# A change to a kernel

A Trainium2 kernel in Tile for eight cores. Each change is traced through the code before it is run; then its result is given, and at the end why.

## The inputs

From the reference program:

~~~python
D_MODEL = 1024
BATCH = 1
SEQ = 512
DEPTH = 2
GRID_W = 64
CTX_LEN = 256
HEAD_DIM = 64
MIX_HALF = D_MODEL // 2
N_MOD = 9
D_FF = ((8 * D_MODEL // 3 + 127) // 128) * 128
EPS = 1e-6
ROPE_THETA = 10000.0
NEG = -1e30
N_EVEN = (DEPTH + 1) // 2
N_ODD = DEPTH // 2
A_HEADS = MIX_HALF // HEAD_DIM
A_KV_HEADS = A_HEADS // 4
WINDOW = 128
A_BLOCK = 128
A_W = A_HEADS * HEAD_DIM
A_KV = A_KV_HEADS * HEAD_DIM
B_GROUPS = MIX_HALF // HEAD_DIM
B_CHUNK = 128
B_W = B_GROUPS * HEAD_DIM
EVEN_SPLIT = [A_W, A_W + A_KV, A_W + 2 * A_KV, A_W + 2 * A_KV + B_W]
EVEN_IN = A_W + 2 * A_KV + 2 * B_W
EVEN_MIX = A_W + B_W
POOL_WINDOWS = (2, 4, 8, 16)
C_GROUPS = len(POOL_WINDOWS)
C_W = MIX_HALF
C_GROUP_W = C_W // C_GROUPS
D_HEADS = MIX_HALF // HEAD_DIM
D_W = D_HEADS * HEAD_DIM
NA_ROWS = 8
NA_COLS = 16
ODD_SPLIT = [C_W, C_W + D_W, C_W + 2 * D_W]
ODD_IN = C_W + 3 * D_W
ODD_MIX = C_W + D_W
kernel_name = 'hybrid_dit_prefix_trunk'
_drawn_inputs = setup_float32
def setup_float32(seed: int = 0) -> dict:
    key = jax.random.key(0)
    ks = jax.random.split(key, 24)
    f32 = jnp.float32
    def nrm(k, shape, sd):
        return jax.random.normal(k, shape, f32) * sd
    d = D_MODEL
    return {
        'x': nrm(ks[0], (BATCH, SEQ, d), 1.0),
        'c': nrm(ks[1], (BATCH, d), 1.0),
        'ctx': nrm(ks[2], (BATCH, CTX_LEN, d), 1.0),
        'c_ctx': nrm(ks[3], (d,), 1.0),
        'ada_w': nrm(ks[4], (DEPTH, d, N_MOD * d), 0.5 * d ** -0.5),
        'ada_b': nrm(ks[5], (DEPTH, N_MOD * d), 0.02),
        'norm_g': 1.0 + nrm(ks[6], (DEPTH, 3, d), 0.05),
        'ffn_w_gu': nrm(ks[7], (DEPTH, 2, d, 2 * D_FF), d ** -0.5),
        'ffn_w_down': nrm(ks[8], (DEPTH, 2, D_FF, d), D_FF ** -0.5),
        'ev_w_in': nrm(ks[9], (N_EVEN, d, EVEN_IN), d ** -0.5),
        'ev_w_out': nrm(ks[10], (N_EVEN, EVEN_MIX, d), EVEN_MIX ** -0.5),
        'a_q_gain': 1.0 + nrm(ks[11], (N_EVEN, HEAD_DIM), 0.05),
        'a_k_gain': 1.0 + nrm(ks[12], (N_EVEN, HEAD_DIM), 0.05),
        'a_sink': nrm(ks[13], (N_EVEN, A_HEADS), 0.5),
        'b_v_gain': 1.0 + nrm(ks[14], (N_EVEN, B_W), 0.05),
        'b_ws': nrm(ks[15], (N_EVEN, B_GROUPS, B_CHUNK, B_CHUNK), B_CHUNK ** -0.5),
        'b_bias': 1.0 + nrm(ks[16], (N_EVEN, B_GROUPS, B_CHUNK), 0.1),
        'od_w_in': nrm(ks[17], (N_ODD, d, ODD_IN), d ** -0.5),
        'od_w_out': nrm(ks[18], (N_ODD, ODD_MIX, d), ODD_MIX ** -0.5),
        'c_w_pool': nrm(ks[19], (N_ODD, C_GROUPS, C_GROUP_W, C_GROUP_W), C_GROUP_W ** -0.5),
        'c_scale': 1.0 + nrm(ks[20], (N_ODD, C_W), 0.1),
        'd_q_gain': 1.0 + nrm(ks[21], (N_ODD, HEAD_DIM), 0.05),
        'd_k_gain': 1.0 + nrm(ks[22], (N_ODD, HEAD_DIM), 0.05),
        'd_rpb': nrm(ks[23], (N_ODD, D_HEADS, 2 * NA_ROWS - 1, 2 * NA_COLS - 1), 0.5),
    }
def setup_float32(seed=0):
    import zlib
    import numpy as np
    out = dict(_drawn_inputs(seed))
    spreads = {}
    factors = {'ctx': 3.138,
     'a_q_gain': 8.0,
     'a_k_gain': 8.0,
     'a_sink': 8.0,
     'b_v_gain': 8.0,
     'b_bias': 3.708,
     'c_scale': 3.056,
     'd_q_gain': 8.0,
     'd_k_gain': 8.0,
     'd_rpb': 8.0}
    for name, (base, spread) in spreads.items():
        noise = np.random.default_rng([zlib.crc32(name.encode()), seed]).standard_normal(out[name].shape)
        drawn = base * np.exp(spread * noise) if base else spread * noise
        out[name] = jnp.asarray(drawn.astype(out[name].dtype))
    for name, factor in factors.items():
        out[name] = (out[name] * factor).astype(out[name].dtype)
    return out
def setup_inputs():
    return {k: jnp.asarray(v).astype(jnp.bfloat16) for k, v in setup_float32(0).items()}
~~~

## The kernel

This version passes the check below. Parts that the changes do not touch are left out, as marked.

~~~python
import numpy as np
import ml_dtypes
from concourse import mybir
import concourse.bass as bass
from concourse.masks import make_identity
BF = mybir.dt.bfloat16
F32 = mybir.dt.float32
I32 = mybir.dt.int32
AF = mybir.ActivationFunctionType
OP = mybir.AluOpType
AX = mybir.AxisListType
ALL = ("core_a", "core_b", "hbm")
GROUPS = [list(range(8))]
EPS = 1e-6
GELU_C = 0.7978845608028654
def input_shard_spec():
    return {
        "ffn_w_down": (None, None, ALL, None),
        "b_v_gain": (None, ALL),
        "b_ws": (None, ALL, None, None),
        "b_bias": (None, ALL, None),
        "a_sink": (None, ALL),
        "c_w_pool": (None, ("core_a", "core_b"), "hbm", None),
        "c_scale": (None, ("core_a", "core_b")),
        "d_rpb": (None, ALL, None, None),
    }
def _rope_tables():
    t = np.arange(512)
    m = 16
    inv = 1.0 / (10000.0 ** (np.arange(m, dtype=np.float32) / m))
    ar = (t // 64).astype(np.float32)[:, None] * inv[None]
    ac = (t % 64).astype(np.float32)[:, None] * inv[None]
    cosv = np.concatenate([np.cos(ar), np.cos(ar), np.cos(ac), np.cos(ac)], 1)
    sinv = np.concatenate([-np.sin(ar), np.sin(ar), -np.sin(ac), np.sin(ac)], 1)
    both = np.stack([cosv, sinv], 1).reshape(4, 128, 2, 64).transpose(1, 2, 0, 3)
    return np.ascontiguousarray(both).astype(np.float32)
def _window_masks():
    i = np.arange(128)[:, None]
    j = np.arange(128)[None, :]
    prev = np.where(j >= i, 0.0, -1e30)
    nxt = np.where(j <= i, 0.0, -1e30)
    return np.stack([prev, nxt], 1).astype(ml_dtypes.bfloat16)
def _col_mask():
    c = np.arange(64)
    qs = np.clip(c - 8, 0, 48)
    kc = np.arange(64)[None, :]
    ok = (kc >= qs[:, None]) & (kc < qs[:, None] + 16)
    m = np.where(ok, 0.0, -1e30).astype(np.float32)
    return np.concatenate([m, m], 0).astype(ml_dtypes.bfloat16)
def _pool_mats():
    t = np.arange(512)
    out = np.zeros((4, 512, 512), np.float32)
    for g, w in enumerate((2, 4, 8, 16)):
        lo = np.clip(t - w // 2, 0, 512)
        hi = np.clip(t + w - w // 2, 0, 512)
        for q in range(512):
            out[g, lo[q]:hi[q], q] = 1.0 / (hi[q] - lo[q])
            out[g, q, q] -= 1.0
    out = out.reshape(4, 4, 128, 512).transpose(0, 2, 1, 3)
    return np.ascontiguousarray(out).astype(ml_dtypes.bfloat16)
LN2 = float(np.log(2.0))
C_, P_, Q_ = (0, 0, 32), (1, 32, 32), (2, 64, 32)
FFN_AT = ("start", "g0", "g1", "g2", "part", "d3", "d7")
class K:
    def __init__(self, tc, ins, outs):
        self.tc, self.nc, self.ins, self.out = tc, tc.nc, ins, outs[0]
    def run(self):
        tc = self.tc
        with (
            tc.sbuf_pool(name="cst", bufs=1) as self.cst,
            tc.sbuf_pool(name="wts", bufs=1) as self.wts,
            tc.sbuf_pool(name="wk", bufs=2) as self.wk,
            tc.sbuf_pool(name="xc", bufs=1) as self.xc,
            tc.psum_pool(name="psA", bufs=4) as self.psA,
            tc.psum_pool(name="psB", bufs=2) as self.psB,
            tc.manual_schedule(),
        ):
            self.body()
    def ps(self):
        return self.psA.tile([128, 512], F32, name="ps", tag="ps")
    def warm(self, t, n):
        for _ in range(n):
            self.nc.tensor.matmul(t[:, 0:512], self.ident[:], self.ident[:].unsqueeze(1).to_broadcast([128, 4, 128]),
                                  start=True, stop=True, skip_group_check=True)
        return t
    def big(self):
        return self.psB.tile([128, 1024], F32, name="big", tag="big")
    def load(self, out, in_):
        return self.nc.sync.dma_start(out=out, in_=in_)
    def dep(self, a, b):
        self.tc.add_manual_dep(a.ins, b.ins.name,
                               mybir.DependencyInfo(mybir.DependencyClass.Sync, mybir.DependencyReason.DATA), reason="pace")
    def wload(self, out, in_):
        d = self.nc.sync.dma_start(out=out, in_=in_)
        if len(self.wq) >= self.pace:
            self.dep(d, self.wq[-self.pace])
        self.wq.append(d)
        return d
    def rsqrt(self, v, n, tag):
        nc, wk = self.nc, self.wk
        V = nc.vector
        new = lambda s: wk.tile([128, n], F32, name="rq", tag=tag + s)
        y, t, u, w, o = [new(c) for c in "ytuwo"]
        nc.scalar.activation(y[:], v.bitcast(I32), AF.Exp, scale=-0.5 * LN2 / 2 ** 23, bias=self.seedb[:])
        V.scalar_tensor_tensor(t[:], y[:], 1 / 0.375 ** 2, y[:], OP.mult, OP.mult)
        V.tensor_tensor(u[:], t[:], v, OP.mult)
        V.scalar_tensor_tensor(w[:], u[:], -10.0 / 3, u[:], OP.add, OP.mult)
        V.scalar_tensor_tensor(o[:], w[:], 5.0, y[:], OP.add, OP.mult)
        return o
    def rsqrt_few(self, src, n, tag, scale, eps=EPS):
        v = self.wk.tile([128, n], F32, name="rv", tag=tag + "v")
        self.nc.gpsimd.tensor_scalar(v[:], src, scale, eps, OP.mult, OP.add)
        o = self.wk.tile([128, n], F32, name="ro", tag=tag + "o")
        self.nc.gpsimd.tensor_tensor(o[:], v[:], self.mhalf[:, 0:n], OP.pow)
        return o
    def setup(self):
        nc, cst, ins = self.nc, self.cst, self.ins
        cc = cst.tile([16, 128], BF, name="cc")
        nc.scalar.preload_act_table(AF.Exp)
        self.load(cc[0:8], ins["c"][0].rearrange("(k p) -> k p", p=128))
        self.load(cc[8:16], ins["c_ctx"][:].rearrange("(k p) -> k p", p=128))
        self.pid = pid = nc.sync.partition_id()
        apid = nc.scalar.partition_id()
        self.hin = hin = cst.tile([96, 1024], BF, name="hin")
        nc.scalar.dma_start(out=hin[0:32], in_=ins["ctx"][0].rearrange("(b q i) f -> q b i f", b=2, q=8)[bass.ds(apid, 1)].rearrange("o b i f -> (o b) i f"))
        nc.scalar.dma_start(out=hin[32:96], in_=ins["x"][0].rearrange("(b q i) f -> q b i f", b=4, q=8)[bass.ds(apid, 1)].rearrange("o b i f -> (o b) i f"))
        self.load_ada(0, [0])
        self.gin = gin = cst.tile([48, 128], BF, name="gin")
        nc.scalar.dma_start(out=gin[:], in_=ins["norm_g"].rearrange("l j (k p) -> (l j k) p", p=128))
        self.ident = cst.tile([128, 128], BF, name="ident")
        make_identity(nc, self.ident[:])
        self.seedb = cst.tile([128, 1], F32, name="seedb")
        nc.vector.memset(self.seedb[:], float(0.5 * LN2 * (127 - 0.043) + np.log(0.375)))
        self.ones_n = cst.tile([128, 128], BF, name="ones_n")
        nc.vector.memset(self.ones_n[:], 1.0 / 1024)
        self.one2 = cst.tile([1, 2], BF, name="one2")
        nc.vector.memset(self.one2[:], 1.0)
        self.mhalf = cst.tile([128, 4], F32, name="mhalf")
        nc.vector.memset(self.mhalf[:], -0.5)
        self.one1 = cst.tile([1, 128], BF, name="one1")
        nc.vector.memset(self.one1[:], 1.0)
        self.epsr = cst.tile([1, 2, 96], BF, name="epsr")
        hi = float(np.float32(EPS).astype(ml_dtypes.bfloat16))
        for i, e in enumerate((hi, EPS - hi)):
            nc.vector.memset(self.epsr[:, i], e)
        self.flip = cst.tile([128, 128], BF, name="flip")
        nc.gpsimd.memset(self.flip[:], 0.0)
        nc.gpsimd.affine_select(out=self.flip[:], in_=self.flip[:], compare_op=OP.not_equal, fill=1.0, base=-127,
                                pattern=[[1, 128]], channel_multiplier=1)
        th = cst.tile([16, 128], F32, name="th")
        nc.scalar.activation(th[:], cc[:], AF.Tanh, scale=0.5)
        nc.vector.tensor_scalar(th[:], th[:], 0.5, 0.5, OP.mult, OP.add)
        s2 = cst.tile([16, 128], BF, name="s2")
        nc.vector.tensor_tensor(s2[:], th[:], cc[:], OP.mult)
        pb = self.ps()[:].bitcast(BF)
        nc.tensor.transpose(pb[:, 0:16], s2[:], self.ident[0:16, 0:16])
        self.sc = cst.tile([128, 16], BF, name="sc")
        nc.vector.tensor_copy(self.sc[:], pb[:, 0:16])
    def setup_h(self):
        nc, cst = self.nc, self.cst
        self.h = cst.tile([128, 8, 96], F32, name="h")
        self.sq0 = self.wk.tile([128, 8, 96], BF, name="sq0", tag="sq0", bufs=1)
# ... lines 163 to 172 left out
        self.gT = cst.tile([128, 48], F32, name="gT")
        nc.vector.tensor_copy(self.gT[:], pb[:, 0:48])
    def load_ada(self, l, gs):
        ins = self.ins
        for g in gs:
            w = 256 if g < 4 else 128
            t = self.wk.tile([128, 8, 256], BF, name="awt", tag="awt", bufs=5)
            c0 = 2048 * g
            for k in (0, 4):
                self.wload(t[:, k:k + 4, 0:w], ins["ada_w"][l].rearrange("(k p) f -> p k f", p=128)[:, k:k + 4, bass.ds(self.pid * w + c0, w)])
            b = self.wk.tile([1, 256], BF, name="abt", tag="abt", bufs=5)
            self.load(b[:, 0:w], ins["ada_b"][l:l + 1, bass.ds(self.pid * w + c0, w)])
            self.awt[l, g] = t
            self.ab[l, g] = b
    def mods(self, l, gs, nm):
        for _ in self.mods_in(l, gs, nm):
            pass
        self.mods_send(nm)
    def mods_in(self, l, gs, nm):
        nc = self.nc
        n = sum(4 if g < 4 else 2 for g in gs)
        mine = self.cst.tile([128, n], F32, name="mm" + nm)
# ... lines 195 to 211 left out
    def mods_send(self, nm):
        l, gs, offs, mine = self.mod_src[nm]
        n = sum(4 if g < 4 else 2 for g in gs)
        every = self.cst.tile([128, 8, n], F32, name="me" + nm)
        with self.tc.collective(replica_groups=GROUPS, shared_outs=[every[:]], sems=1, stream="M") as cc:
            i = cc.remote_dma_broadcast_einops(every[:], mine[:], remote_sem=cc.sems[0], repeat="R p f -> S p R f")
            cc.wait_inc(cc.sems[0], i, acquire=[every[:]])
        self.mod_src[nm] = (l, gs, offs, every)
    def mods_use(self, nm):
        nc = self.nc
        l, gs, offs, every = self.mod_src[nm]
        for g in gs:
            for v in ([2 * g, 2 * g + 1] if g < 4 else [8]):
                mv = self.cst.tile([128, 8, 2], F32, name="mv%s_%d" % (nm, v))
                if g < 4:
                    src = every[:, 4 * (v % 2):4 * (v % 2) + 4, offs[g]:offs[g] + 4].rearrange("p r (a s) -> p r a s", s=2)
                    dst = mv[:].rearrange("p (r a) s -> p r a s", a=2)
                else:
                    src, dst = every[:, :, offs[g]:offs[g] + 2], mv[:]
                j = v % 3
                sub = v // 3
                if j == 1:
                    gs_ = self.gT[:, (l * 3 + sub) * 8:(l * 3 + sub) * 8 + 8]
                    if g < 4:
                        gs_ = gs_.rearrange("p (r a) -> p r a", a=2).unsqueeze(3).to_broadcast([128, 4, 2, 2])
                    else:
                        gs_ = gs_.unsqueeze(2).to_broadcast([128, 8, 2])
                    nc.vector.scalar_tensor_tensor(dst, src, 1.0, gs_, OP.add, OP.mult)
                elif j == 2 and sub != 1:
                    nc.vector.tensor_scalar(dst, src, 0.25, None, OP.mult)
                else:
                    nc.vector.tensor_copy(dst, src)
                self.E[l, v] = mv
    def mv(self, l, v, mb):
        s = 1 if mb[0] == 0 else 0
        return self.E[l, v][:, :, s:s + 1]
    def block(self, ags=(), a2as=(), more=()):
        outs = []
        self.sem = {}
        for sub, mb in ags:
            m, c0, n = mb
            shape = [128, 8, 8, n] if sub != 1 else [128, n // 16, 8, 128]
            za = self.za[m] = self.xc.tile(shape, BF, name="za", tag="za%d" % m)
            self.sem["g", m] = len(outs)
            outs.append(za[:])
        for mb in a2as:
            m, c0, n = mb
            for hh in range(2):
                got = self.got[m, hh] = self.xc.tile([128, 8, 4, n], BF, name="got", tag="got%d_%d" % (m, hh))
                self.send[m, hh] = self.xc.tile([128, 8, 4, n], BF, name="send", tag="send%d_%d" % (m, hh))
                self.sem["a", m, hh] = len(outs)
                outs.append(got[:])
        for key, t in more:
            self.sem[key] = len(outs)
            outs.append(t)
        return self.tc.collective(replica_groups=GROUPS, shared_outs=outs, sems=len(outs), stream="S")
# ... lines 268 to 279 left out
        cc.wait_inc(sem, i, acquire=[za[:]])
    def a2a_send(self, cc, mb, hh):
        m, c0, n = mb
        got, send = self.got[m, hh], self.send[m, hh]
        sem = cc.sems[self.sem["a", m, hh]]
        i = cc.remote_dma_broadcast_einops(got[:].rearrange("p r k t -> p r (k t)"), send[:].rearrange("p r k t -> p r (k t)"),
                                           remote_sem=sem, rearrange="R p S f -> S p R f")
        cc.wait_inc(sem, i, acquire=[got[:]])
    def n_sq(self, mb, hh):
        m, c0, n = mb
        if hh == 0:
            self.sq[m] = self.wk.tile([128, 8, 32], BF, name="sq", tag="sq", bufs=3)
        k = slice(4 * hh, 4 * hh + 4)
        self.nc.scalar.activation(self.sq[m][:, k, :], self.h[:, k, c0:c0 + n], AF.Square)
    def n_ha(self, l, sub, mb):
        m, c0, n = mb
        ha = self.ha[m] = self.wk.tile([128, 8, 32], F32, name="ha", tag="ha", bufs=3)
        self.nc.gpsimd.tensor_tensor(ha[:], self.h[:, :, c0:c0 + n], self.mv(l, 3 * sub + 1, mb).to_broadcast([128, 8, n]), OP.mult)
    def eps_in(self, p, n):
        for i in range(2):
            self.nc.tensor.matmul(p[:, 0:n], self.one1[:], self.epsr[:, i, 0:n], start=(i == 0), stop=False)
    def n_ss(self, mb, big=False, hot=0):
        nc = self.nc
        m, c0, n = mb
        p = self.warm(self.big() if big else self.ps(), hot)
        self.eps_in(p, n)
        for k in range(8):
            nc.tensor.matmul(p[:, 0:n], self.ones_n[:], self.sq[m][:, k, :], start=False, stop=(k == 7))
        self.ssp[m] = p
    def n_rs(self, mb):
        m, c0, n = mb
        self.rs[m] = self.rsqrt(self.ssp[m][:, 0:n], 32, "n")
    def n_z(self, l, sub, mb):
# ... lines 313 to 316 left out
        if sub != 1:
            z = self.wk.tile([128, 8, n], BF, name="z", tag="z%d" % m, bufs=1)
            nc.vector.tensor_tensor(z[:], ha[:], self.mv(l, 3 * sub, mb).to_broadcast([128, 8, n]), OP.add)
        else:
            z = self.wk.tile([128, n // 16, 8, 16], BF, name="z", tag="z%d" % m, bufs=1)
# ... lines 322 to 324 left out
    def tree(self, mb, hh):
        nc, wk = self.nc, self.wk
        m, c0, n = mb
        w = 4 * n
        g = self.got[m, hh][:].rearrange("p r k t -> p r (k t)")
        a = wk.tile([128, 4, w], BF, name="ra", tag="ra")
        nc.vector.tensor_tensor(a[:], g[:, 0:4], g[:, 4:8], OP.add)
        b = wk.tile([128, 2, w], BF, name="rb", tag="rb")
        nc.vector.tensor_tensor(b[:], a[:, 0:2], a[:, 2:4], OP.add)
        c = wk.tile([128, 4, n], F32, name="rc", tag="rc")
        nc.vector.tensor_tensor(c[:].rearrange("p k t -> p (k t)"), b[:, 0], b[:, 1], OP.add)
        return c
    def reduce(self, mb, hh):
        m, c0, n = mb
        c = self.tree(mb, hh)
        hs = self.h[:, 4 * hh:4 * hh + 4, c0:c0 + n]
        self.nc.vector.tensor_tensor(hs, hs, c[:], OP.add)
    def R_pe(self, mb, norm=True, hs=(0, 1)):
        m, c0, n = mb
        for hh in hs:
            g = self.got[m, hh]
            p = self.ps()
            for r in range(8):
                self.nc.tensor.matmul(p[:, 0:4 * n], self.ident[:], g[:, r].rearrange("p k t -> p (k t)"), start=(r == 0), stop=(r == 7))
            hs_ = self.h[:, 4 * hh:4 * hh + 4, c0:c0 + n]
            self.nc.vector.tensor_tensor(hs_, hs_, p[:, 0:4 * n].rearrange("p (k t) -> p k t", t=n), OP.add)
            if norm:
                self.n_sq(mb, hh)
    def R(self, mb, norm=True, hs=(0, 1)):
        for hh in hs:
            self.reduce(mb, hh)
            if norm:
                self.n_sq(mb, hh)
    def N(self, l, sub, mb):
        self.n_ha(l, sub, mb)
        self.n_ss(mb)
        self.N2(l, sub, mb)
    def N2(self, l, sub, mb):
        self.n_rs(mb)
        self.n_z(l, sub, mb)
        self.ag_send(self.cc, sub, mb)
    def load_gu(self, l, f):
        i = 2 * l + f
        wg = self.wts.tile([128, 8, 704], BF, name="wg%d" % i, tag="wg", bufs=3)
        src = self.ins["ffn_w_gu"][l, f].rearrange("(k p) f -> p k f", p=128)
        for k in (0, 4):
            for u in range(2):
                self.wload(wg[:, k:k + 4, 352 * u:352 * u + 352], src[:, k:k + 4, bass.ds(self.pid * 352 + 2816 * u, 352)])
        self.Wg[l, f] = wg
    def load_down(self, l, f, after=None):
        i = 2 * l + f
        wd = self.wts.tile([128, 3, 1024], BF, name="wd%d" % i, tag="wd", bufs=3)
        d = self.ins["ffn_w_down"][l, f]
        w = self.wload(wd[:, 0, :], d[0:128])
        if after is not None:
            self.dep(w, after)
        self.wload(wd[:, 1, :], d[128:256])
        self.wload(wd[0:96, 2, :], d[256:352])
        self.Wd[l, f] = wd
# ... lines 384 to 396 left out
    def ffn(self, l, f, mb, hooks=None, ags=(), late=False, inside=False, hot=0):
        nc, wk = self.nc, self.wk
        m, c0, n = mb
        T = 8 * n
        hooks = hooks or {}
        assert all(k in FFN_AT for k in hooks)
        def at(pt):
            for fn in hooks.get(pt, ()):
                fn()
        zall = self.za[m]
        wg = self.Wg[l, f]
        act = [wk.tile([128, 256], BF, name="act", tag="act%d" % i) for i in range(3)]
        def up():
            at("start")
            for mt in range(3):
# ... lines 412 to 417 left out
                e = wk.tile([128, 256], F32, name="eg", tag="eg")
# ... lines 419 to 425 left out
            def part(d, mts):
                for mt in mts:
                    if mt == 0 and (d % 2 == 0 or d == 7):
                        pt = self.ps()
                        ps[d] = pt[:, 0:T]
                        if d < 6:
                            ps[d + 1] = pt[:, T:2 * T]
                    mm = 128 if mt < 2 else 96
                    nc.tensor.matmul(ps[d], wd[0:mm, mt, 128 * d:128 * d + 128], act[mt][0:mm],
                                     start=(mt == 0 and (d % 2 == 0 or d == 7)), stop=(mt == 2), skip_group_check=True)
# ... lines 436 to 457 left out
    def attn_S(self, b, keys, mask):
        nc, wk = self.nc, self.wk
# ... lines 460 to 481 left out
        w = o
        if self.sink is not None:
            nc.tensor.matmul(s[:, o:o + 1], self.one1[:], self.sink[:], start=True, stop=True, skip_group_check=True)
            w = o + 1
        nm = wk.tile([128, 1], F32, name="nmax", tag="nmax", bufs=4)
        nc.vector.tensor_reduce(nm[:], s[:, 0:w], AX.X, OP.max, negate=True)
        pr = wk.tile([128, 776], BF, name="prob", tag="prob", bufs=3)
        sm = wk.tile([128, 1], F32, name="psum", tag="psum", bufs=4)
        nc.scalar.activation(pr[:, 0:w], s[:, 0:w], AF.Exp, bias=nm[:], accum_out=sm[:])
        return pr, sm
    def attn_T(self, st, nk, hot=0):
        nc, wk = self.nc, self.wk
        pr, sm = st
        ptb = self.warm(self.ps(), hot)[:].bitcast(BF)
        for j in range(nk):
            nc.tensor.transpose(ptb[:, 128 * j:128 * j + 128], pr[:, 128 * j:128 * j + 128], self.ident[:])
        pT = wk.tile([128, 768], BF, name="probT", tag="probT", bufs=3)
        w = 128 * (nk // 2) if nk == 6 else 0
        if w:
            nc.vector.tensor_copy(pT[:, 0:w], ptb[:, 0:w])
        nc.scalar.copy(pT[:, w:128 * nk], ptb[:, w:128 * nk])
        rc = wk.tile([128, 1], F32, name="prec", tag="prec", bufs=4)
        nc.vector.reciprocal(rc[:], sm[:])
        return pT, rc
    def attn_V(self, st, keys, out):
        nc = self.nc
        pT, rc = st
        o = self.ps()
        for j, kb in enumerate(keys):
            nc.tensor.matmul(o[:, 0:64], pT[:, 128 * j:128 * j + 128], self.v[kb], start=(j == 0), stop=(j == len(keys) - 1))
        nc.vector.tensor_scalar(out, o[:, 0:64], rc[:], None, OP.mult)
    def attn(self, todo, hot=(0, 0)):
        n = len(todo)
        st, tt = {}, {}
        def S(i):
            st[i] = self.attn_S(*todo[i][:3])
        def T(i):
            tt[i] = self.attn_T(st[i], len(todo[i][1]), hot[min(i, 1)])
        def V(i):
            self.attn_V(tt[i], todo[i][1], todo[i][3])
        for i in range(n + 2):
            if i < n:
                S(i)
            if 0 <= i - 2 < n:
                V(i - 2)
            if 0 <= i - 1 < n:
                T(i - 1)
            yield
    def out_proj(self, l, mb, mixT, wo):
        nc = self.nc
        for d in range(8):
            p = self.ps()
            nc.tensor.matmul(p[:, 0:256], wo[:, 128 * d:128 * d + 128], mixT[:], start=True, stop=True)
            self.copy_out(l, 1, mb, d, p, d % 2)
            if d % 4 == 3:
                self.a2a_send(self.cc, mb, d // 4)
    def heads_T(self, mb, qr, need_q=True, hot=0):
        nc = self.nc
        m = mb[0]
        pb = self.warm(self.ps(), hot)[:].bitcast(BF)
        for a in ((1, 0) if need_q else (1,)):
            for j in range(2):
                o = 256 * a + 128 * j
                nc.tensor.transpose(pb[0:64, o:o + 128], qr[:, j, a], self.ident[:])
        k = self.kTm[m] = self.xc.tile([64, 256], BF, name="kT", tag="kT%d" % m)
        nc.scalar.copy(k[:], pb[0:64, 256:512])
        if need_q:
            q = self.xc.tile([64, 256], BF, name="qT", tag="qT%d" % m)
            nc.vector.tensor_copy(q[:], pb[0:64, 0:256])
        for j in range(2):
            self.kT[2 * m + j] = k[:, 128 * j:128 * j + 128]
            if need_q:
                self.qT[2 * m + j] = q[:, 128 * j:128 * j + 128]
    def load_even(self):
        nc, cst, ins, pid = self.nc, self.cst, self.ins, self.pid
        w = ins["ev_w_in"][0].rearrange("(k p) f -> p k f", p=128)
        self.wev = self.wts.tile([128, 8, 320], BF, name="wev", tag="wmix")
# ... lines 559 to 561 left out
        self.gb = cst.tile([128, 3, 64], BF, name="gb")
# ... lines 563 to 565 left out
        self.snk = cst.tile([1, 1], BF, name="snk")
        self.load(self.snk[:], ins["a_sink"][0:1])
        self.bia = cst.tile([128, 1], BF, name="bia")
        self.load(self.bia[:], ins["b_bias"][0].rearrange("o i -> i o"))
        self.wsn = cst.tile([128, 128], BF, name="wsn")
        self.load(self.wsn[:], ins["b_ws"][0, 0])
        self.wmask = cst.tile([128, 2, 128], BF, name="wmask")
        self.load(self.wmask[:], nc.inline_tensor(_window_masks(), name="wmask_c")[:])
        self.rope = cst.tile([128, 2, 4, 64], F32, name="rope")
        self.wload(self.rope[:], nc.inline_tensor(_rope_tables(), name="rope_c")[:])
        self.woe = self.wts.tile([128, 1024], BF, name="woe", tag="wo", bufs=2)
        self.wload(self.woe[0:64], ins["ev_w_out"][0, bass.ds(pid * 64, 64)])
        self.wload(self.woe[64:128], ins["ev_w_out"][0, bass.ds(pid * 64 + 512, 64)])
    def setup_even(self):
        nc, cst = self.nc, self.cst
        gb, rope = self.gb, self.rope
        V = nc.vector
        self.gq = cst.tile([128, 2, 64], F32, name="gq")
        V.tensor_scalar(self.gq[:, 0], gb[:, 0], 0.125, None, OP.mult)
        V.tensor_copy(self.gq[:, 1], gb[:, 1])
        self.gv = cst.tile([128, 64], F32, name="gv")
        V.tensor_copy(self.gv[:], gb[:, 2])
        self.gbias = cst.tile([128, 1], F32, name="gbias")
        V.tensor_scalar(self.gbias[:], self.bia[:], 0.5, None, OP.mult)
        pb = self.ps()[:].bitcast(BF)
        nc.tensor.transpose(pb[:, 0:128], self.wsn[:], self.ident[:])
        self.wsT = cst.tile([128, 128], BF, name="wsT")
        nc.scalar.mul(self.wsT[:], pb[:, 0:128], 0.5)
    def setup_rope(self):
        nc, cst, rope = self.nc, self.cst, self.rope
        V = nc.vector
        self.ropeC = cst.tile([128, 4, 2, 64], F32, name="ropeC")
        self.ropeS = cst.tile([128, 4, 2, 64], F32, name="ropeS")
        gsw = cst.tile([128, 2, 64], F32, name="gsw")
        g4 = self.gq[:].rearrange("p q (a b i) -> p (q a) b i", a=2, b=2)
        s4 = gsw[:].rearrange("p q (a b i) -> p (q a) b i", a=2, b=2)
        for b in range(2):
            V.tensor_copy(s4[:, :, b], g4[:, :, 1 - b])
        for out, i, g in ((self.ropeC, 0, self.gq), (self.ropeS, 1, gsw)):
            V.tensor_tensor(out[:], rope[:, i].unsqueeze(2).to_broadcast([128, 4, 2, 64]),
                            g[:].unsqueeze(1).to_broadcast([128, 4, 2, 64]), OP.mult)
    def even_part(self, mb, hot=0):
        nc, xc, wk = self.nc, self.xc, self.wk
        V = nc.vector
        m = mb[0]
        z = self.za[m]
        pt = self.big()
        p = pt[:].rearrange("p (j f) -> p j f", j=2)
        for j in range(2):
            for k in range(8):
                nc.tensor.matmul(p[:, j, 0:320], z[:, j, k], self.wev[:, k, :], start=(k == 0), stop=(k == 7))
            yield
        qk4 = p[:, :, 0:128].rearrange("p j (a d) -> p j a d", a=2)
        sq = wk.tile([128, 2, 2, 64], F32, name="sq2", tag="qsq")
        nc.scalar.activation(sq[:], qk4, AF.Square)
        uv = wk.tile([128, 2, 2, 64], F32, name="uv", tag="uv", bufs=3)
        nc.scalar.copy(uv[:].rearrange("p j a d -> p j (a d)"), p[:, :, 192:320])
        v = xc.tile([128, 2, 64], BF, name="v", tag="v%d" % m)
        nc.scalar.copy(v[:], p[:, :, 128:192])
        self.v[2 * m], self.v[2 * m + 1] = v[:, 0], v[:, 1]
        rp = wk.tile([128, 2, 128], F32, name="rp", tag="rp")
        ss = wk.tile([128, 4], F32, name="ss2", tag="qss")
        sums = lambda: V.tensor_reduce(ss[:], sq[:].rearrange("p j a d -> p (j a) d"), AX.X, OP.add)
        if m:
            x0 = 2 * m - 2
            fl = lambda t: t[:, x0:x0 + 2].rearrange("p t a d -> p t (a d)")
            sums()
            V.tensor_tensor(rp[:], p[:, :, 0:128], fl(self.ropeC), OP.mult)
            t2 = wk.tile([128, 2, 128], F32, name="rt2", tag="rt2")
            g = lambda t: t.rearrange("p j (g b i) -> p j g b i", b=2, i=16)
            for b in range(2):
                V.tensor_tensor(g(t2[:])[:, :, :, b], g(p[:, :, 0:128])[:, :, :, 1 - b], g(fl(self.ropeS))[:, :, :, b], OP.mult)
        else:
            V.tensor_tensor(rp[:], p[:, :, 0:128], self.gq[:].rearrange("p a d -> p (a d)").unsqueeze(1).to_broadcast([128, 2, 128]), OP.mult)
            sums()
        rs = self.rsqrt_few(ss[:], 4, "q", 1.0 / 64)
        if m:
            V.tensor_tensor(rp[:], rp[:], t2[:], OP.add)
        yield
        qr = wk.tile([128, 2, 2, 64], BF, name="qr", tag="qr")
        V.tensor_tensor(qr[:].rearrange("p j a d -> p (j a) d"), rp[:].rearrange("p j (a d) -> p (j a) d", a=2),
                        rs[:].unsqueeze(2).to_broadcast([128, 4, 64]), OP.mult)
        yield
        self.heads_T(mb, qr, True, hot)
        self.uv[m] = uv
        yield
    def gmlp(self, mb):
        nc, wk = self.nc, self.wk
        V = nc.vector
        m = mb[0]
        uv = self.uv[m]
        x2 = wk.tile([128, 2, 2, 64], F32, name="x2", tag="x2")
        fl = lambda t: t[:].rearrange("p j a d -> p (j a d)")
        nc.scalar.activation(x2[:], uv[:], AF.Square)
        V.scalar_tensor_tensor(fl(x2), fl(x2), 1.0 / 0.044715, fl(uv), OP.add, OP.mult)
        nc.scalar.activation(x2[:], x2[:], AF.Tanh, scale=GELU_C * 0.044715)
        yield
        gl = wk.tile([128, 2, 2, 64], F32, name="gl", tag="gl")
        V.scalar_tensor_tensor(fl(gl), fl(x2), 1.0, fl(uv), OP.add, OP.mult)
        vv = wk.tile([128, 2, 64], F32, name="vv", tag="vv")
        sq = wk.tile([128, 2, 64], F32, name="sq2", tag="gsq")
        nc.scalar.activation(sq[:], gl[:, :, 1], AF.Square)
        nc.gpsimd.tensor_tensor(vv[:], gl[:, :, 1], self.gv[:].unsqueeze(1).to_broadcast([128, 2, 64]), OP.mult)
        yield
        ss = wk.tile([128, 2], F32, name="ss2", tag="gss")
        V.tensor_reduce(ss[:], sq[:], AX.X, OP.add)
        rv = self.rsqrt_few(ss[:], 2, "g", 1.0 / 64, 4 * EPS)
        yield
        vb = wk.tile([128, 2, 64], BF, name="vb", tag="vb")
        V.tensor_tensor(vb[:], vv[:], rv[:].unsqueeze(2).to_broadcast([128, 2, 64]), OP.mult)
        pm = self.warm(self.ps(), 2 if m else 0)
        nc.tensor.matmul(pm[:, 0:128], self.wsT[:], vb[:].rearrange("p t d -> p (t d)"), start=True, stop=True)
        yield
        V.scalar_tensor_tensor(self.cat[m][:, :, 1], pm[:, 0:128].rearrange("p (t d) -> p t d", t=2), self.gbias[:], gl[:, :, 0], OP.add, OP.mult)
        yield
    def even_out(self, l, mb, hot=0):
        nc = self.nc
        m = mb[0]
        pb = self.warm(self.ps(), hot)[:].bitcast(BF)
        for j in range(2):
            nc.tensor.transpose(pb[:, 128 * j:128 * j + 128], self.cat[m][:, j].rearrange("p a d -> p (a d)"), self.ident[:])
        mixT = self.wk.tile([128, 256], BF, name="mixT", tag="mixT")
        nc.vector.tensor_copy(mixT[:], pb[:, 0:256])
        self.out_proj(l, mb, mixT, self.woe)
    def even_item(self, b):
        mask = lambda b, kb: None if b < 2 or kb < 2 or kb == b else self.wmask[:, 0 if kb < b else 1]
        keys = [0, 1] if b < 2 else [0, 1] + list(range(max(2, b - 1), min(5, b + 1) + 1))
        return b, keys, mask, self.cat[b // 2][:, b % 2, 0]
    def load_odd(self):
        nc, cst, ins, pid = self.nc, self.cst, self.ins, self.pid
        self.woo = self.wts.tile([128, 1024], BF, name="woo", tag="wo", bufs=2)
        self.wload(self.woo[0:64], ins["od_w_out"][0, bass.ds(pid * 64 + 512, 64)])
        self.wog = self.wts.tile([128, 1024], BF, name="wog")
        self.wload(self.wog[:], ins["od_w_out"][0, bass.ds((pid // 2) * 128, 128)])
        self.wp = cst.tile([64, 128], BF, name="wp")
        self.load(self.wp[:], ins["c_w_pool"][0, 0])
        self.csc = cst.tile([128, 1], BF, name="csc")
        self.load(self.csc[:], ins["c_scale"][:].rearrange("o i -> i o"))
        self.gb2 = cst.tile([128, 2, 64], BF, name="gb2")
        self.load(self.gb2[:, 0], ins["d_q_gain"][0:1].to_broadcast([128, 64]))
        self.load(self.gb2[:, 1], ins["d_k_gain"][0:1].to_broadcast([128, 64]))
        rp = nc.dram_tensor("rpb_pad", [576], BF)
        rb = cst.tile([1, 576], BF, name="rb")
# ... lines 709 to 711 left out
        self.rrun = cst.tile([128, 468], BF, name="rrun")
        self.load(self.rrun[:], bass.AP(rp[:].tensor, 0, [[31, 2], [1, 64], [1, 468]]))
        self.cm = cst.tile([128, 64], BF, name="cm")
        self.load(self.cm[:], nc.inline_tensor(_col_mask(), name="cmask_c")[:])
    def load_od_in(self):
        ins, pid = self.ins, self.pid
        w = ins["od_w_in"][0].rearrange("(k p) f -> p k f", p=128)
        self.wod = self.wts.tile([128, 8, 256], BF, name="wod", tag="wmix")
        for i, c0 in enumerate((512, 0, 1024, 1536)):
            self.wload(self.wod[:, :, 64 * i:64 * i + 64], w[:, :, bass.ds(pid * 64 + c0, 64)])
        self.pm = self.cst.tile([128, 4, 512], BF, name="pm")
        src = self.nc.inline_tensor(_pool_mats(), name="pool_c")[bass.ds(pid // 2, 1)].rearrange("o p t f -> (o p) t f")
        for t in (0, 2):
            self.wload(self.pm[:, t:t + 2], src[:, t:t + 2])
    def setup_gd(self):
        cst, V = self.cst, self.nc.vector
        self.gd = cst.tile([128, 2, 64], F32, name="gd")
        V.tensor_scalar(self.gd[:, 0], self.gb2[:, 0], 0.125, None, OP.mult)
        V.tensor_copy(self.gd[:, 1], self.gb2[:, 1])
        self.c32 = cst.tile([128, 1], F32, name="c32")
        V.tensor_copy(self.c32[:], self.csc[:])
    def setup_odd(self, part):
        nc, cst = self.nc, self.cst
        V = nc.vector
        c32 = self.c32
        if part == 1:
            pb = self.ps()[:].bitcast(BF)
            nc.tensor.transpose(pb[:, 0:64], self.wp[:], self.ident[0:64, 0:64])
            self.wpT = cst.tile([128, 64], BF, name="wpT")
            nc.scalar.activation(self.wpT[:], pb[:, 0:64], AF.Copy, scale=c32[:])
            return
        if part == 2:
            for hh in range(2):
                p = self.ps()
                nc.tensor.matmul(p[64:128, :], self.wpT[:], self.wog[:, 512 * hh:512 * hh + 512], start=True, stop=True)
                nc.scalar.copy(self.woo[64:128, 512 * hh:512 * hh + 512], p[64:128, :])
            return
        self.tab = cst.tile([128, 14, 64], BF, name="tab")
        r = self.rrun[:]
        for hh in range(2):
            p = self.ps()
            src = bass.AP(r.tensor, r.offset + 217 * hh, [list(r.ap[0]), [31, 7], [1, 64]])
            nc.tensor.matmul(p[:, 0:448], self.flip[:], src, start=True, stop=False)
            nc.tensor.matmul(p[:, 0:448], self.ident[:], self.cm[:].unsqueeze(1).to_broadcast([128, 7, 64]), start=False, stop=True)
            nc.scalar.copy(self.tab[:, 7 * hh:7 * hh + 7], p[:, 0:448].rearrange("p (r c) -> p r c", c=64))
    def odd_part(self, mb, hot=(0, 0)):
        nc, xc, wk = self.nc, self.xc, self.wk
        V = nc.vector
# ... lines 760 to 763 left out
        c0 = 0 if m else 128
        self.warm(pt, hot[0])
        for j in range(2):
            for k in range(8):
                nc.tensor.matmul(p[:, j, c0:256], z[:, j, k], self.wod[:, k, c0:], start=(k == 0), stop=(k == 7))
            yield
        a0 = 0 if m else 1
        na = 2 - a0
        src = p[:, :, 0:256].rearrange("p j (a x d) -> p j a x d", a=2, x=2)[:, :, a0:, 0]
        sq = wk.tile([128, 2, 2, 64], F32, name="sq2", tag="qsq")
        nc.scalar.activation(sq[:, :, 0:na], src, AF.Square)
        v = xc.tile([128, 2, 64], BF, name="v", tag="v%d" % m)
        nc.scalar.copy(v[:], p[:, :, 192:256])
        self.v[2 * m], self.v[2 * m + 1] = v[:, 0], v[:, 1]
        if m:
            xp = xc.tile([128, 2, 64], BF, name="xp", tag="xp%d" % m)
            nc.scalar.copy(xp[:], p[:, :, 64:128])
            self.xp[2 * m], self.xp[2 * m + 1] = xp[:, 0], xp[:, 1]
        rp = wk.tile([128, 2, 2, 64], F32, name="rp", tag="rp")
        ss = wk.tile([128, 2, 2], F32, name="ss2", tag="qss")
        V.tensor_reduce(ss[:, :, a0:], sq[:, :, 0:na], AX.X, OP.add)
        V.tensor_tensor(rp[:, :, a0:], src, self.gd[:, a0:].unsqueeze(1).to_broadcast([128, 2, na, 64]), OP.mult)
        if m == 0:
            V.memset(ss[:, :, 0:1], 64.0)
        rs = self.rsqrt_few(ss[:].rearrange("p j a -> p (j a)"), 4, "q", 1.0 / 64)
        yield
        qr = wk.tile([128, 2, 2, 64], BF, name="qr", tag="qr")
        V.tensor_tensor(qr[:, :, a0:], rp[:, :, a0:],
                        rs[:].rearrange("p (j a) -> p j a", a=2)[:, :, a0:].unsqueeze(3).to_broadcast([128, 2, na, 64]), OP.mult)
        yield
        self.heads_T(mb, qr, m != 0, hot[1])
        yield
    def pool(self):
        nc = self.nc
        p = self.warm(self.ps(), 5)
        for b in range(2, 6):
            nc.tensor.matmul(p[64:128, :], self.xp[b], self.pm[:, b - 2], start=(b == 2), stop=(b == 5))
        for i in range(2):
            self.mixT[i] = self.xc.tile([128, 256], BF, name="mixo", tag="mixo%d" % i)
            nc.scalar.copy(self.mixT[i][64:128, :], p[64:128, 256 * i:256 * i + 256])
    def odd_out(self, l, mb, mid=None):
        nc = self.nc
        i = mb[0] - 1
        pb = self.ps()[:].bitcast(BF)
        for j in range(2):
            nc.tensor.transpose(pb[0:64, 128 * j:128 * j + 128], self.at[i][:, j], self.ident[:])
        nc.vector.tensor_copy(self.mixT[i][0:64, :], pb[0:64, 0:256])
        if mid:
            mid()
        self.out_proj(l, mb, self.mixT[i], self.woo)
    def final(self, mb, hh, pe):
        nc, wk = self.nc, self.wk
        m, c0, n = mb
        g = self.got[m, hh]
        hb = wk.tile([128, 4, 32], BF, name="hb", tag="hb")
# ... lines 819 to 831 left out
        om = wk.tile([rows, w], BF, name="om", tag="om%d" % rows, bufs=1)
# ... lines 833 to 837 left out
        self.cc.wait_inc(sem, i, acquire=[oe])
        yield
    def store(self, mb, hh, engs):
        m = mb[0]
        o = self.out[0].rearrange("(b r i) f -> b i r f", b=4, r=8)
        oe = self.oe[m, hh]
        w = oe.shape[2]
        for q in range(512 // w):
            for j in range(2):
                p0, f0 = 32 * q + 16 * j, 512 * hh + w * q
                engs[(q + j) % len(engs)].dma_start(out=o[2 * m - 2 + j, :, :, f0:f0 + w], in_=oe[p0:p0 + 16])
    def body(self):
# ... lines 850 to 852 left out
        self.ssp, self.sq, self.rs, self.ha, self.z, self.za = {}, {}, {}, {}, {}, {}
        self.got, self.send, self.qT, self.kT, self.kTm, self.v, self.xp, self.cat, self.mixT, self.uv = {}, {}, {}, {}, {}, {}, {}, {}, {}, {}
        C, P, Q = C_, P_, Q_
# ... lines 856 to 859 left out
        sq = self.sq0
# ... lines 861 to 864 left out
        rs = self.rsqrt(p[:, 0:96], 96, "i")
        def ha_of(mb):
            m, c0, n = mb
            ha = self.ha[m] = self.wk.tile([128, 8, 32], F32, name="ha", tag="ha", bufs=3)
            nc.vector.tensor_tensor(ha[:], self.h[:, :, c0:c0 + n], rs[:, c0:c0 + n].unsqueeze(1).to_broadcast([128, 8, n]), OP.mult)
        ha_of(C)
        with self.block([(0, C), (0, P), (0, Q)]) as cc:
            self.mods_use("a")
            for mb in (C, P, Q):
# ... lines 874 to 878 left out
                z = self.z[m] = self.wk.tile([128, 8, n], BF, name="z", tag="z%d" % m, bufs=1)
# ... lines 880 to 899 left out
        def mods_b():
            self.mods(0, [1], "b")
            self.mods_use("b")
        def mods_d():
            self.mods(0, [2, 3, 4], "d")
        nx = lambda g, k=1: (lambda: [next(g, None) for _ in range(k)])
        R = lambda mb: (lambda: self.R(mb))
        N = lambda l, sub, mb: (lambda: self.N(l, sub, mb))
        def side(l, sub, mb, pe=False, end="d3"):
            r = self.R_pe if pe else self.R
            return {"g0": [] if pe else [lambda: r(mb, False, (0,))],
                    "g1": [lambda: r(mb, False, (0, 1) if pe else (1,))],
                    "g2": [lambda: self.n_sq(mb, 0), lambda: self.n_sq(mb, 1), lambda: self.n_ha(l, sub, mb)],
                    "part": [lambda: self.n_ss(mb, True)], end: [lambda: self.N2(l, sub, mb)]}
        def fast(l, sub, mb):
            return {"g0": [lambda: self.R_pe(mb), lambda: self.n_ha(l, sub, mb)],
                    "g1": [lambda: self.n_ss(mb), lambda: self.N2(l, sub, mb)]}
        def both(a, *more):
            out = {k: list(v) for k, v in a.items()}
            for o in more:
                for k, v in o.items():
                    out.setdefault(k, []).extend(v)
            return out
        for m in range(3):
            self.cat[m] = self.xc.tile([128, 2, 2, 64], BF, name="cat", tag="cat%d" % m)
        self.ffn(0, 0, C, {"g2": [mods_b]}, late=True, hot=12)
        mods_d()
        self.ffn(0, 0, P, both({"g0": [lambda: self.mods_use("d")]}, side(0, 1, C), {"d7": [self.setup_even, self.setup_rope]}), [(1, C)])
        ec, ep, eq = self.even_part(C, 3), self.even_part(P), self.even_part(Q)
        gc, gp, gq = self.gmlp(C), self.gmlp(P), self.gmlp(Q)
        self.ffn(0, 0, Q, both({"g1": [nx(ec, 2)], "d7": [nx(ec)]}, side(0, 1, P, end="d7"), {"g2": [nx(ec)], "d3": [nx(ec)]}), [(1, P)])
        self.sink = self.snk
        with self.block([(1, Q)], [C]) as self.cc:
            atc = self.attn([self.even_item(0), self.even_item(1)], (3, 0))
            mc = self.mods_in(1, [0, 1, 2, 3, 4], "c")
            next(mc)
            next(atc)
            self.R_pe(Q, True, (0,))
            self.R_pe(Q, True, (1,))
            next(atc)
            self.n_ha(0, 1, Q)
            self.n_ss(Q)
            nx(gc)()
            self.N2(0, 1, Q)
            next(atc)
            next(mc)
            next(atc)
            nx(ep, 2)()
            nx(gc)()
            nx(gc)()
            nx(ep)()
            nx(eq, 2)()
            next(mc)
            nx(ep)()
            nx(gc)()
            nx(eq)()
            nx(ep)()
            nx(gc)()
            nx(eq)()
            next(mc)
            self.even_out(0, C, 7)
        nx(eq)()
        at = self.attn([self.even_item(b) for b in (2, 3, 4, 5)], (2, 2))
        nx(gp)()
        next(at)
        nx(gp)()
        nx(gq)()
        next(mc)
        self.mods_send("c")
        next(at)
        nx(gp)()
        nx(gq)()
        with self.block([(2, C)]) as self.cc:
            self.R_pe(C)
            self.n_ha(0, 2, C)
            next(at)
            self.n_ss(C)
            nx(gp)()
            nx(gq)()
            self.N2(0, 2, C)
            next(at)
            nx(gp)()
        with self.block([(2, P)], [P, Q, C]) as self.cc:
            self.even_out(0, P, 2)
            nx(gq, 2)()
            self.ffn(0, 1, C, {"g0": [nx(at)],
                               "g1": [nx(at)],
                               "g2": [lambda: self.R_pe(P), lambda: self.n_ha(0, 2, P), lambda: self.even_out(0, Q)],
                               "part": [lambda: self.n_ss(P, True), lambda: self.N2(0, 2, P)],
                               "d7": [lambda: self.R_pe(Q), lambda: self.n_ha(0, 2, Q), lambda: self.mods_use("c")]}, inside=True)
        self.ffn(0, 1, P, both({"start": [lambda: self.n_ss(Q, False, 4)], "g0": [lambda: self.N2(0, 2, Q)]}, side(1, 0, C, True)), [(2, Q), (0, C)])
        self.ffn(0, 1, Q, both(side(1, 0, P), {"d7": [self.setup_gd]}), [(0, P)])
        self.ffn(1, 0, C, side(1, 0, Q), [(0, Q)])
        self.ffn(1, 0, P, side(1, 1, C), [(1, C)])
        oc, op, oq = self.odd_part(C), self.odd_part(P, (1, 0)), self.odd_part(Q, (4, 0))
        self.ffn(1, 0, Q, both({"g1": [nx(oc, 2)], "d7": [nx(oc)]}, side(1, 1, P, end="d7"), {"g2": [nx(oc)], "d3": [nx(oc)]}), [(1, P)])
        self.sink = None
        self.at = [self.xc.tile([128, 2, 64], BF, name="at", tag="at%d" % i) for i in range(2)]
        at = self.attn([(b, [2, 3, 4, 5, 0, 1], "bias", self.at[b // 2 - 1][:, b % 2]) for b in range(2, 6)], (4, 0))
        with self.block([(1, Q)], [P]) as self.cc:
            self.setup_odd(0)
# ... lines 1001 to 1014 left out
            for _ in range(4):
                next(at)
            self.odd_out(1, P)
            next(at)
# ... lines 1019 to 1022 left out
            def norm_p():
                self.n_ss(P)
                self.N2(1, 2, P)
# ... lines 1026 to 1028 left out
        oe = self.wts.tile([64, 2, 8, 256], BF, name="oe", tag="wg", bufs=3)
        self.oe[1, 0], self.oe[1, 1] = oe[:, 0], oe[:, 1]
        self.oe[2, 0] = self.wts.tile([64, 8, 256], BF, name="oeq0", tag="wd", bufs=3)[:]
        self.oe[2, 1] = self.wts.tile([32, 8, 512], BF, name="oeq1", tag="wg", bufs=3)[:]
# ... lines 1033 to 1042 left out
def kernel(tc, ins, outs):
    K(tc, ins, outs).run()
~~~

## The check

Each version is built for the chip and then run in the instruction-level simulator with its race detector on. The run must end, and the outputs must be finite and agree with the reference within bounds. A version can fail by a data race, a semaphore race, a deadlock, NaN or inf, wrong values, a read of memory that it has not written, or a refusal by the build. The simulator fills memory that was never written with NaN and refuses most reads of bytes that still belong to an earlier tile. Tile gives a tile its slot at its first write; tiles of one tag take their slots in the order in which the code first writes them, while other ready work may be reordered; a deadlock over slots is found when the kernel is built. The race detector takes semaphore waits and drains, with what follows from them, as order. Queue order serves between TensorE's matmuls and transposes, except in the row-tile case below; on another engine it does not order a compute instruction's write after an earlier compute instruction's read, whatever the distance. It also counts as data races, when nothing orders them, two engines on one PSUM bank and 32-partition quadrant, reads included; two matmuls from different row tiles of one tiling mode into one bank and quadrant; and two Pool instructions in which different Q7 cores both read or both write the same 16 partitions, the cores being counted from each operand's start partition. A wait on an engine's compute instruction covers its earlier compute instructions. Most reads of SBUF or PSUM bytes last written under another tensor's name are refused, padding included.

## Change 1, to the kernel above

~~~diff
--- before.py
+++ after.py
@@ -107,11 +107,9 @@
         V.scalar_tensor_tensor(w[:], u[:], -10.0 / 3, u[:], OP.add, OP.mult)
         V.scalar_tensor_tensor(o[:], w[:], 5.0, y[:], OP.add, OP.mult)
         return o
-    def rsqrt_few(self, src, n, tag, scale, eps=EPS):
-        v = self.wk.tile([128, n], F32, name="rv", tag=tag + "v")
-        self.nc.gpsimd.tensor_scalar(v[:], src, scale, eps, OP.mult, OP.add)
+    def rsqrt_few(self, v, n, tag, eps=EPS):
         o = self.wk.tile([128, n], F32, name="ro", tag=tag + "o")
-        self.nc.gpsimd.tensor_tensor(o[:], v[:], self.mhalf[:, 0:n], OP.pow)
+        self.nc.gpsimd.tensor_scalar(o[:], v, eps, -0.5, OP.add, OP.pow)
         return o
     def setup(self):
         nc, cst, ins = self.nc, self.cst, self.ins
@@ -617,7 +615,7 @@
             yield
         qk4 = p[:, :, 0:128].rearrange("p j (a d) -> p j a d", a=2)
         sq = wk.tile([128, 2, 2, 64], F32, name="sq2", tag="qsq")
-        nc.scalar.activation(sq[:], qk4, AF.Square)
+        nc.scalar.activation(sq[:], qk4, AF.Square, scale=0.125)
         uv = wk.tile([128, 2, 2, 64], F32, name="uv", tag="uv", bufs=3)
         nc.scalar.copy(uv[:].rearrange("p j a d -> p j (a d)"), p[:, :, 192:320])
         v = xc.tile([128, 2, 64], BF, name="v", tag="v%d" % m)
@@ -638,7 +636,7 @@
         else:
             V.tensor_tensor(rp[:], p[:, :, 0:128], self.gq[:].rearrange("p a d -> p (a d)").unsqueeze(1).to_broadcast([128, 2, 128]), OP.mult)
             sums()
-        rs = self.rsqrt_few(ss[:], 4, "q", 1.0 / 64)
+        rs = self.rsqrt_few(ss[:], 4, "q")
         if m:
             V.tensor_tensor(rp[:], rp[:], t2[:], OP.add)
         yield
@@ -664,12 +662,12 @@
         V.scalar_tensor_tensor(fl(gl), fl(x2), 1.0, fl(uv), OP.add, OP.mult)
         vv = wk.tile([128, 2, 64], F32, name="vv", tag="vv")
         sq = wk.tile([128, 2, 64], F32, name="sq2", tag="gsq")
-        nc.scalar.activation(sq[:], gl[:, :, 1], AF.Square)
+        nc.scalar.activation(sq[:], gl[:, :, 1], AF.Square, scale=0.125)
         nc.gpsimd.tensor_tensor(vv[:], gl[:, :, 1], self.gv[:].unsqueeze(1).to_broadcast([128, 2, 64]), OP.mult)
         yield
         ss = wk.tile([128, 2], F32, name="ss2", tag="gss")
         V.tensor_reduce(ss[:], sq[:], AX.X, OP.add)
-        rv = self.rsqrt_few(ss[:], 2, "g", 1.0 / 64, 4 * EPS)
+        rv = self.rsqrt_few(ss[:], 2, "g", 4 * EPS)
         yield
         vb = wk.tile([128, 2, 64], BF, name="vb", tag="vb")
         V.tensor_tensor(vb[:], vv[:], rv[:].unsqueeze(2).to_broadcast([128, 2, 64]), OP.mult)
@@ -771,7 +769,7 @@
         na = 2 - a0
         src = p[:, :, 0:256].rearrange("p j (a x d) -> p j a x d", a=2, x=2)[:, :, a0:, 0]
         sq = wk.tile([128, 2, 2, 64], F32, name="sq2", tag="qsq")
-        nc.scalar.activation(sq[:, :, 0:na], src, AF.Square)
+        nc.scalar.activation(sq[:, :, 0:na], src, AF.Square, scale=0.125)
         v = xc.tile([128, 2, 64], BF, name="v", tag="v%d" % m)
         nc.scalar.copy(v[:], p[:, :, 192:256])
         self.v[2 * m], self.v[2 * m + 1] = v[:, 0], v[:, 1]
@@ -784,8 +782,8 @@
         V.tensor_reduce(ss[:, :, a0:], sq[:, :, 0:na], AX.X, OP.add)
         V.tensor_tensor(rp[:, :, a0:], src, self.gd[:, a0:].unsqueeze(1).to_broadcast([128, 2, na, 64]), OP.mult)
         if m == 0:
-            V.memset(ss[:, :, 0:1], 64.0)
-        rs = self.rsqrt_few(ss[:].rearrange("p j a -> p (j a)"), 4, "q", 1.0 / 64)
+            V.memset(ss[:, :, 0:1], 1.0)
+        rs = self.rsqrt_few(ss[:].rearrange("p j a -> p (j a)"), 4, "q")
         yield
         qr = wk.tile([128, 2, 2, 64], BF, name="qr", tag="qr")
         V.tensor_tensor(qr[:, :, a0:], rp[:, :, a0:],
~~~

### Trace

**Step 1. The hunks in order.**
- `rsqrt_few`: the parameter `src` becomes `v`, `scale` is dropped, the tile `rv` (tags "qv", "gv") is gone, and two Pool instructions become one `tensor_scalar` with `OP.add, OP.pow`. `self.mhalf` loses its reader here.
- `even_part`: the Square into `sq` (tag "qsq") from PSUM gets `scale=0.125`; the call loses `1.0 / 64`.
- `gmlp`: the Square into `sq` (tag "gsq") from `gl` gets `scale=0.125`; the call keeps `4 * EPS`.
- `odd_part`: the Square from `src` gets `scale=0.125`; the `memset` of the q half of `ss` for m == 0 goes from 64.0 to 1.0; the call loses `1.0 / 64`.
- No semaphore, collective, PSUM tile or loop is touched by name.

**Step 2. Arguments of the new calls.** The signature is now `rsqrt_few(self, v, n, tag, eps=EPS)`. The even call `(ss[:], 4, "q")` takes eps = 1e-6. The gmlp call `(ss[:], 2, "g", 4 * EPS)` puts 4e-6 in the fourth place after self, which is `eps`. The odd call passes the [128, 4] rearrangement of `ss`. All three printed callers are converted. The left-out lines of `odd_part`, `final` and the setups could hold another caller in principle; they are not shown and nothing printed points to one.

**Step 3. Value in `even_part`.** An ACTIVATE computes `func(scale * in + bias)`, as the Trainium skill's "ScalarE: Activation LUTs" states. So Square now gives (x/8)^2 = x^2/64. `sums()` reduces over d, 64 elements, from [128, 4, 64] into `ss` [128, 4]: the mean square. Before, the raw sum was multiplied by 1/64 on Pool. Scaling by 2^-3 before the square is a power-of-two shift, so at most ordinary rounding differs. Then `o = (ss + 1e-6)^-0.5`, where before it was `(ss/64 + 1e-6)^-0.5` on the raw sum. These are equal. The `rp` product reads the unscaled `p[:, :, 0:128]`, not `sq`, so nothing else picks up the 1/64.

**Step 4. Does anything else read the scaled `sq` tiles?** In `even_part` only `sums` reads it; in `gmlp` only `V.tensor_reduce(ss[:], sq[:], AX.X, OP.add)`; in the printed `odd_part` only the reduce into `ss[:, :, a0:]`. The squares of `n_sq` use other tiles and are unchanged. The scaling stays inside the norm.

**Step 5. `gmlp`.** `gl` is (tanh + 1) * u, twice the gelu, so its mean square is four times larger and eps is 4 * EPS. With `scale=0.125` the sum over 64 gives the mean of `gl^2`; plus 4e-6; power -0.5. `vv` still uses raw `gl` times `gv`. The ratio is unchanged.

**Step 6. `odd_part`, m = 0.** `a0` is 1 and `na` is 1. The reduce writes `ss[:, :, 1:]` from `sq[:, :, 0:1]`; the memset fills `ss[:, :, 0:1]`. All four columns are written before Pool reads them. With 1.0 the q columns yield (1 + 1e-6)^-0.5, as 64/64 did before. `qr` reads only `[:, :, a0:]` of `rs`, so those columns are filler; finite filler. For m = 1, 2, `a0` is 0 and the reduce alone covers all four columns.

**Step 7. Order of the operations in the one instruction.** The old form `tensor_scalar(v[:], src, scale, eps, OP.mult, OP.add)` shows the convention: first scalar with the first op, second scalar with the second. The new `tensor_scalar(o[:], v, eps, -0.5, OP.add, OP.pow)` is (v + eps) to the power -0.5. The base is a sum of squares plus a positive eps, so no zero or negative base reaches the power; NaN does not arise.

**Step 8. Is the operand legal on Pool?** `ss` is a `wk` tile, SBUF, fp32; `o` is SBUF, fp32. No PSUM operand reaches GpSimd. The passing code already ran a two-immediate `tensor_scalar` and, separately, `OP.pow` on the same engine. Whether the pair add, pow in one Pool `tensor_scalar` is accepted the Trainium skill does not say; both the op and the instruction form appear on that engine in the kernel, so a refusal has no printed ground but stays as the leftover doubt. The ScalarE scale is an immediate, a form already used by `AF.Tanh, scale=0.5`.

**Step 9. Could the merge lose an order?** Writers of `ss` are VectorE (`tensor_reduce`, and the `memset` at m = 0). The reader is now the single Pool instruction. Tile records that read against those writes and makes Pool wait on VectorE's later one, which covers the earlier. The consumer, `V.tensor_tensor(qr...)` or `vb`, reads `o` and waits on that Pool instruction's completion. The removed pair had an internal Pool-to-Pool edge through `v`; with `v` gone that edge has nothing to protect. The Trainium skill's "GPSIMD Engine Reference" warns that consecutive Pool instructions are no barrier between Q7 cores, but that hazard needs different cores on the same partitions; `ss`, `o`, `vv` and the `ha` of `n_ha` all start at partition 0 and span 128, so core k stays on its own 16.

**Step 10. Slot reuse.** "qss" has 2 slots. Parts C, P, Q write `ss` three times in the even layer: slots 0, 1, 0. The third, VectorE's reduce for Q, must follow Pool's read for C; the release depends on all accessors, which now include the one `tensor_scalar`. "qo" likewise: Q's `o` in slot 0 waits for VectorE's `qr` of C, which precedes it: C's generator is carried to its end inside the `ffn(0, 0, Q)` hooks. The odd parts go on in the same rotation. No new tile is made, and tags "qv", "gv" vanish, so a new slot cycle is unlikely and space shrinks.

**Step 11. `mhalf` without a reader.** `cst.tile([128, 4])` and its memset remain. A written, unread tile in a one-buffer pool holds its bytes and blocks nobody. The dependency it gave Pool on VectorE's setup memset disappears; Pool's new instruction still waits on a much later VectorE reduce, and no other printed line leaned on the lost one.

**Step 12. PSUM timing.** The Squares of `even_part` and `odd_part` read the same PSUM columns on ScalarE as before; neighbours on the bank, the ScalarE copies and VectorE products, keep their accesses and tracked order. Nothing new touches a bank.

**Step 13. Weighing.** No race, deadlock, unwritten read or wrong value came out of the steps. The riskiest new access is Pool's direct read of `ss` into the power; `V.tensor_reduce(ss[:], ...)`, with `V.memset(ss[:, :, 0:1], 1.0)` at m = 0, writes all of it first, and Tile orders it. The small remaining doubt is the build's acceptance of add, pow on Pool. The forecast is a pass.

Verdict before the run: it passes the check (chance of passing: 90 in 100).

### Result

The version was refused by the build.

~~~text
AssertionError: tensor_scalar on nc.gpsimd: op0=add and op1=pow must each be one of bypass, add, subtract, mult, max, min, is_equal, is_gt, is_ge, is_le, is_lt, the Pool engine's TENSOR_SCALAR op set (neuron-cc: NCC_IXCG966 "Instruction engine check failed (Pool)"; a bit-vector op pair is a Vector-engine-only form there, NCC_IBIR766). not_equal and the bit-vector ops run on nc.vector.tensor_scalar; divide, pow, mod and abs_max on neither engine's tensor_scalar
~~~

## Why change 1 failed

Another version passed the same check. Against the failing version (the hunks that bear on the fault; 11 others are left out):

~~~diff
--- before.py
+++ after.py
@@ -107,9 +107,11 @@
         V.scalar_tensor_tensor(w[:], u[:], -10.0 / 3, u[:], OP.add, OP.mult)
         V.scalar_tensor_tensor(o[:], w[:], 5.0, y[:], OP.add, OP.mult)
         return o
-    def rsqrt_few(self, v, n, tag, eps=EPS):
+    def rsqrt_few(self, src, n, tag, scale, eps=EPS):
+        v = self.wk.tile([128, n], F32, name="rv", tag=tag + "v")
+        self.nc.gpsimd.tensor_scalar(v[:], src, scale, eps, OP.mult, OP.add)
         o = self.wk.tile([128, n], F32, name="ro", tag=tag + "o")
-        self.nc.gpsimd.tensor_scalar(o[:], v, eps, -0.5, OP.add, OP.pow)
+        self.nc.gpsimd.tensor_tensor(o[:], v[:], self.mhalf[:, 0:n], OP.pow)
         return o
     def setup(self):
         nc, cst, ins = self.nc, self.cst, self.ins
~~~

The refused line is in `rsqrt_few`: `self.nc.gpsimd.tensor_scalar(o[:], v, eps, -0.5, OP.add, OP.pow)`. The message names it by its ops: a `tensor_scalar` on `nc.gpsimd` with op0=add and op1=pow. Each op must be in the Pool set that the message lists. `add` is in it and `pow` is not, and the message adds that `pow` is on neither engine's `tensor_scalar`. So the pair is not the trouble, nor is any operand, shape or order; the second op alone suffices. It fires when the builder meets the first call of `rsqrt_few`, before any run. The rule comes from the message.

The first hunk cures it. It restores `self.nc.gpsimd.tensor_scalar(v[:], src, scale, eps, OP.mult, OP.add)`, whose two ops are both listed, and takes the power with `self.nc.gpsimd.tensor_tensor(o[:], v[:], self.mhalf[:, 0:n], OP.pow)`. That is another instruction, and the passing versions show that the build accepts `pow` there. The illegal instruction is gone, not hidden. The scaling arithmetic of change 1 (squares of x/8, summed over 64 elements) is not what was refused; its values are not run.

On a chip. The build refuses this version, so no program exists and nothing reaches a chip.

The trace in hindsight. Step 8 went wrong. It stood at the right place and asked whether "the pair add, pow in one Pool `tensor_scalar` is accepted", then set the doubt aside because "both the op and the instruction form appear on that engine in the kernel". They appear in different instructions: `tensor_scalar` with `OP.mult, OP.add`, and `OP.pow` only in `tensor_tensor`. Acceptance of an op in one form was taken, unchecked, as acceptance in the other.

"No printed ground" was also wrong. The kernel fills a tile, `nc.vector.memset(self.mhalf[:], -0.5)`, whose only printed reader was the removed `tensor_tensor`: a whole tile for a constant exponent, where an immediate of `tensor_scalar` would have been the simpler form. That detour was a printed hint of a limit on `tensor_scalar`, though not proof. Step 11 handled the same tile as a mere leftover and did not ask why it existed.

Step 13 carried the doubt forward but the verdict kept the pass at 90. It also named Pool's direct read of `ss` as the riskiest new access, yet the removed `tensor_scalar` on Pool already read `ss` through `src`; what was new was the op applied to it.

To carry over. When a change moves an ALU op from `tensor_tensor` into an immediate of `tensor_scalar` on Pool, check that op against the set of that exact instruction on that engine; here `pow` passes in the first and is refused in the second.
